# Rescheduling of the RWKV block's manually ordered section: value-weight splitting and key-rate work moved between PE, DVE and Activation

A Trainium2 kernel in Tile, reviewed for correctness before it was run.

## The reference

~~~python
import math
import jax, jax.numpy as jnp
from jax import lax
import numpy as np
D_MODEL = 1024
BATCH = 1
SEQ = 256
DEPTH = 2
N_HEADS = 16
HEAD_DIM = D_MODEL // N_HEADS
MOBA_BLOCK = 256
MOBA_TOPK = 3
Q_CHUNK = 32
ROPE_THETA = 10000.0
RWKV_HEAD = 64
RWKV_HEADS = D_MODEL // RWKV_HEAD
DECAY_LORA = 64
AAA_LORA = 64
GATE_LORA = 128
LNX_EPS = 64e-5
D_FF = ((8 * D_MODEL // 3 + 127) // 128) * 128
CONV_WIDTH = 3
N_MIXERS = 2
N_ATTN_LAYERS = (DEPTH + N_MIXERS - 1) // N_MIXERS
N_RWKV_LAYERS = DEPTH // N_MIXERS
RMS_EPS = 1e-6
kernel_name = 'moba_rwkv7_convffn_hybrid'
def rms_norm(x, g):
    xf = x.astype(jnp.float32)
    y = xf * lax.rsqrt(jnp.mean(xf * xf, axis=-1, keepdims=True) + RMS_EPS)
    return (y * g.astype(jnp.float32)).astype(x.dtype)
def rope_tables(seq):
    inv = 1.0 / (ROPE_THETA ** (jnp.arange(0, HEAD_DIM, 2, dtype=jnp.float32) / HEAD_DIM))
    ang = jnp.arange(seq, dtype=jnp.float32)[:, None] * inv[None, :]
    ang = jnp.concatenate([ang, ang], axis=-1)
    return jnp.cos(ang), jnp.sin(ang)
def apply_rope(t, cos, sin):
    half = HEAD_DIM // 2
    rot = jnp.concatenate([-t[..., half:], t[..., :half]], axis=-1)
    return t * cos.astype(t.dtype) + rot * sin.astype(t.dtype)
def moba_attention(x, w_qkv, w_o, cos, sin):
    B, S, D = x.shape
    H, Dh = N_HEADS, HEAD_DIM
    qkv = x @ w_qkv
    q, k, v = jnp.split(qkv, 3, axis=-1)
    to_heads = lambda t: t.reshape(B, S, H, Dh).transpose(0, 2, 1, 3)
    q = apply_rope(to_heads(q), cos, sin)
    k = apply_rope(to_heads(k), cos, sin)
    v = to_heads(v)
    scale = 1.0 / math.sqrt(Dh)
    nb = -(-S // MOBA_BLOCK)
    pad = nb * MOBA_BLOCK - S
    kb = jnp.pad(k, ((0, 0), (0, 0), (0, pad), (0, 0))).reshape(B, H, nb, MOBA_BLOCK, Dh)
    vb = jnp.pad(v, ((0, 0), (0, 0), (0, pad), (0, 0))).reshape(B, H, nb, MOBA_BLOCK, Dh)
    kmean = jnp.mean(kb.astype(jnp.float32), axis=3)
    gate = jnp.einsum('bhsd,bhnd->bhsn', q.astype(jnp.float32), kmean)
    qblk = jnp.arange(S) // MOBA_BLOCK
    past = jnp.arange(nb)[None, :] < qblk[:, None]
    gate = jnp.where(past, gate, -jnp.inf)
    k_sel = min(MOBA_TOPK, nb)
    _, gidx = lax.top_k(gate, k_sel)
    gvalid = gidx < qblk[:, None]
    bi = jnp.arange(B)[:, None, None, None]
    hi = jnp.arange(H)[None, :, None, None]
    def chunk(c):
        s0 = c * Q_CHUNK
        qc = lax.dynamic_slice_in_dim(q, s0, Q_CHUNK, axis=2)
        idc = lax.dynamic_slice_in_dim(gidx, s0, Q_CHUNK, axis=2)
        vdc = lax.dynamic_slice_in_dim(gvalid, s0, Q_CHUNK, axis=2)
        kg = kb[bi, hi, idc]
        vg = vb[bi, hi, idc]
        s_sel = jnp.einsum('bhqd,bhqjtd->bhqjt', qc, kg) * scale
        s_sel = jnp.where(vdc[..., None], s_sel, -jnp.inf)
        s_sel = s_sel.reshape(B, H, Q_CHUNK, k_sel * MOBA_BLOCK)
        own = s0 // MOBA_BLOCK
        ko = lax.dynamic_index_in_dim(kb, own, axis=2, keepdims=False)
        vo = lax.dynamic_index_in_dim(vb, own, axis=2, keepdims=False)
        s_own = jnp.einsum('bhqd,bhtd->bhqt', qc, ko) * scale
        qpos = s0 + jnp.arange(Q_CHUNK)
        kpos = own * MOBA_BLOCK + jnp.arange(MOBA_BLOCK)
        s_own = jnp.where(kpos[None, :] <= qpos[:, None], s_own, -jnp.inf)
        s_all = jnp.concatenate([s_sel, s_own], axis=-1).astype(jnp.float32)
        p = jax.nn.softmax(s_all, axis=-1).astype(v.dtype)
        p_sel = p[..., :k_sel * MOBA_BLOCK].reshape(B, H, Q_CHUNK, k_sel, MOBA_BLOCK)
        p_own = p[..., k_sel * MOBA_BLOCK:]
        return (jnp.einsum('bhqjt,bhqjtd->bhqd', p_sel, vg)
                + jnp.einsum('bhqt,bhtd->bhqd', p_own, vo))
    out = lax.map(chunk, jnp.arange(S // Q_CHUNK))
    out = out.transpose(1, 0, 3, 2, 4).reshape(B, S, D)
    return out @ w_o
def rwkv7_time_mix(x, mu, w_rkv, w0, w1, w2, a0, a1, a2, g1, g2, k_k, k_a, r_k,
                   lnx_w, lnx_b, w_o):
    B, S, D = x.shape
    H, N = RWKV_HEADS, RWKV_HEAD
    f32 = jnp.float32
    x_prev = jnp.pad(x[:, :-1], ((0, 0), (1, 0), (0, 0)))
    xx = x_prev - x
    xr, xw, xk, xv, xa, xg = [x + xx * mu[n] for n in range(6)]
    rkv = jnp.einsum('nbsd,nde->nbse', jnp.stack([xr, xk, xv]), w_rkv)
    r, k, v = rkv[0], rkv[1], rkv[2]
    w = -jax.nn.softplus(-(w0 + jnp.tanh(xw @ w1) @ w2).astype(f32)) - 0.5
    decay = jnp.exp(-jnp.exp(w))
    a = jax.nn.sigmoid((a0 + (xa @ a1) @ a2).astype(f32))
    g = jax.nn.sigmoid(xg @ g1) @ g2
    heads = lambda t: t.astype(f32).reshape(B, S, H, N)
    r, k, v, decay, a = heads(r), heads(k), heads(v), heads(decay), heads(a)
    kk = k * k_k.astype(f32).reshape(H, N)
    kk = kk / jnp.maximum(jnp.sqrt(jnp.sum(kk * kk, axis=-1, keepdims=True)), 1e-12)
    k = k * (1.0 + (a - 1.0) * k_a.astype(f32).reshape(H, N))
    def step(state, inp):
        r_t, w_t, k_t, v_t, kk_t, a_t = inp
        sa = jnp.einsum('bhvk,bhk->bhv', state, -kk_t)
        state = (state * w_t[:, :, None, :]
                 + sa[..., None] * (kk_t * a_t)[:, :, None, :]
                 + v_t[..., None] * k_t[:, :, None, :])
        y = jnp.einsum('bhvk,bhk->bhv', state, r_t)
        return state, y
    tm = lambda t: jnp.swapaxes(t, 0, 1)
    _, y = lax.scan(step, jnp.zeros((B, H, N, N), f32),
                    (tm(r), tm(decay), tm(k), tm(v), tm(kk), tm(a)))
    y = jnp.swapaxes(y, 0, 1)
    mean = jnp.mean(y, axis=-1, keepdims=True)
    var = jnp.mean(jnp.square(y - mean), axis=-1, keepdims=True)
    yn = ((y - mean) * lax.rsqrt(var + LNX_EPS)).reshape(B, S, D)
    yn = yn * lnx_w.astype(f32) + lnx_b.astype(f32)
    bonus = (jnp.sum(r * k * r_k.astype(f32), axis=-1, keepdims=True) * v).reshape(B, S, D)
    return ((yn + bonus).astype(x.dtype) * g) @ w_o
def conv_ffn(x, w_gate, w_up, conv_w, conv_b, w_down):
    gt = x @ w_gate
    gt = lax.conv_general_dilated(
        gt, conv_w[:, None, :].astype(gt.dtype), window_strides=(1,),
        padding=[(CONV_WIDTH - 1, 0)], dimension_numbers=('NWC', 'WIO', 'NWC'),
        feature_group_count=gt.shape[-1]) + conv_b
    return (jax.nn.silu(gt) * (x @ w_up)) @ w_down
def setup_inputs(seed: int = 0) -> dict:
    key = jax.random.key(seed)
    ks = iter(jax.random.split(key, 40))
    nrm = lambda shape, s: jax.random.normal(next(ks), shape, jnp.float32) * s
    D, F, H, N = D_MODEL, D_FF, RWKV_HEADS, RWKV_HEAD
    NA, NR = N_ATTN_LAYERS, N_RWKV_LAYERS
    return {
        'x': nrm((BATCH, SEQ, D), 1.0),
        'norm_mix': 1.0 + nrm((DEPTH, D), 0.02),
        'norm_ffn': 1.0 + nrm((DEPTH, D), 0.02),
        'norm_final': 1.0 + nrm((D,), 0.02),
        'attn_w_qkv': nrm((NA, D, 3 * D), D ** -0.5),
        'attn_w_o': nrm((NA, D, D), D ** -0.5),
        'rwkv_mu': jax.random.uniform(next(ks), (NR, 6, D), jnp.float32),
        'rwkv_w_rkv': nrm((NR, 3, D, D), D ** -0.5),
        'rwkv_w0': -1.0 + nrm((NR, D), 0.5),
        'rwkv_w1': nrm((NR, D, DECAY_LORA), D ** -0.5),
        'rwkv_w2': nrm((NR, DECAY_LORA, D), 0.5 * DECAY_LORA ** -0.5),
        'rwkv_a0': nrm((NR, D), 0.1),
        'rwkv_a1': nrm((NR, D, AAA_LORA), D ** -0.5),
        'rwkv_a2': nrm((NR, AAA_LORA, D), 0.5 * AAA_LORA ** -0.5),
        'rwkv_g1': nrm((NR, D, GATE_LORA), D ** -0.5),
        'rwkv_g2': nrm((NR, GATE_LORA, D), GATE_LORA ** -0.5),
        'rwkv_k_k': 0.85 + nrm((NR, D), 0.05),
        'rwkv_k_a': 1.0 + nrm((NR, D), 0.05),
        'rwkv_r_k': nrm((NR, H, N), 0.1),
        'rwkv_lnx_w': 1.0 + nrm((NR, D), 0.02),
        'rwkv_lnx_b': nrm((NR, D), 0.02),
        'rwkv_w_o': nrm((NR, D, D), D ** -0.5),
        'ffn_w_gate': nrm((DEPTH, D, F), D ** -0.5),
        'ffn_w_up': nrm((DEPTH, D, F), D ** -0.5),
        'ffn_conv_w': nrm((DEPTH, CONV_WIDTH, F), CONV_WIDTH ** -0.5),
        'ffn_conv_b': nrm((DEPTH, F), 0.02),
        'ffn_w_down': nrm((DEPTH, F, D), F ** -0.5),
    }
def reference(x, norm_mix, norm_ffn, norm_final, attn_w_qkv, attn_w_o,
              rwkv_mu, rwkv_w_rkv, rwkv_w0, rwkv_w1, rwkv_w2, rwkv_a0, rwkv_a1,
              rwkv_a2, rwkv_g1, rwkv_g2, rwkv_k_k, rwkv_k_a, rwkv_r_k,
              rwkv_lnx_w, rwkv_lnx_b, rwkv_w_o,
              ffn_w_gate, ffn_w_up, ffn_conv_w, ffn_conv_b, ffn_w_down):
    S = x.shape[1]
    cos, sin = rope_tables(S)
    h = x
    for i in range(DEPTH):
        xn = rms_norm(h, norm_mix[i])
        j = i // N_MIXERS
        if i % N_MIXERS == 0:
            h = h + moba_attention(xn, attn_w_qkv[j], attn_w_o[j], cos, sin)
        else:
            h = h + rwkv7_time_mix(
                xn, rwkv_mu[j], rwkv_w_rkv[j], rwkv_w0[j], rwkv_w1[j], rwkv_w2[j],
                rwkv_a0[j], rwkv_a1[j], rwkv_a2[j], rwkv_g1[j], rwkv_g2[j],
                rwkv_k_k[j], rwkv_k_a[j], rwkv_r_k[j], rwkv_lnx_w[j], rwkv_lnx_b[j],
                rwkv_w_o[j])
        h = h + conv_ffn(rms_norm(h, norm_ffn[i]), ffn_w_gate[i], ffn_w_up[i],
                         ffn_conv_w[i], ffn_conv_b[i], ffn_w_down[i])
    return rms_norm(h, norm_final)
_first_inputs = setup_inputs
def setup_inputs(seed=0):
    import zlib
    import numpy as np
    out = dict(_first_inputs(seed))
    spreads = {}
    factors = {'norm_mix': 2.684,
     'norm_final': 9.023,
     'rwkv_k_k': 37.85,
     'rwkv_lnx_w': 25.426,
     'rwkv_lnx_b': 25.843,
     'ffn_conv_b': 3.569,
     'norm_ffn': 4.052}
    for name, (base, spread) in spreads.items():
        noise = np.random.default_rng([zlib.crc32(name.encode()), seed]).standard_normal(out[name].shape)
        drawn = base * np.exp(spread * noise) if base else spread * noise
        out[name] = __import__('jax').numpy.asarray(drawn.astype(out[name].dtype))
    for name, factor in factors.items():
        out[name] = (out[name] * factor).astype(out[name].dtype)
    return out
_narrow_inputs = setup_inputs
def setup_inputs(seed=0):
    out = dict(_narrow_inputs(seed))
    wider = {'norm_final': 3.38, 'rwkv_k_k': 4.82, 'rwkv_lnx_w': 3.63, 'rwkv_lnx_b': 3.68}
    for name, times in wider.items():
        mean = out[name].mean()
        out[name] = (mean + times * (out[name] - mean)).astype(out[name].dtype)
    return out
_drawn_inputs = setup_inputs
def setup_inputs(seed=0):
    import zlib
    import numpy as np
    out = dict(_drawn_inputs(seed))
    spreads = {}
    factors = {}
    for name, (base, spread) in spreads.items():
        noise = np.random.default_rng([zlib.crc32(name.encode()), seed]).standard_normal(out[name].shape)
        drawn = base * np.exp(spread * noise) if base else spread * noise
        out[name] = __import__('jax').numpy.asarray(drawn.astype(out[name].dtype))
    for name, factor in factors.items():
        out[name] = (out[name] * factor).astype(out[name].dtype)
    return out
~~~

## The kernel before

This version passed the check below.

Parts that the change does not touch are left out, as marked.

~~~python
import math
from contextlib import ExitStack, nullcontext
from itertools import chain
import concourse.bass as bass
import concourse.tile as tile
from concourse import mybir
F32 = mybir.dt.float32
F32R = mybir.dt.float32r
I32 = mybir.dt.int32
AF = mybir.ActivationFunctionType
OP = mybir.AluOpType
AX = mybir.AxisListType.X
S, D, H, N, FF = 256, 1024, 16, 64, 2816
KT, FT, C = D // 128, FF // 128, 128
NB = 17
RMS_EPS, LNX_EPS = 1e-6, 64e-5
DEC = math.exp(-0.5)
NEG = -1e30
VEC = {}
_o = 0
for _n, _w in (("mix0", 8), ("mix1", 8), ("ffn0", 8), ("ffn1", 8), ("final", 8), ("mu", 48), ("w0", 8), ("a0", 8),
               ("k_k", 8), ("k_a", 8), ("r_k", 8), ("lnx_w", 8), ("lnx_b", 8), ("cw0", 66), ("cw1", 66),
# ... lines 23 to 25 left out
NVEC = _o
CON = {}
# ... lines 28 to 32 left out
NCON = _o
class Ring:
    def __init__(self, tl, n, width):
        self.tl, self.n, self.w, self.i = tl, n, width, 0
    def next(self):
        i = self.i % self.n
        self.i += 1
# ... lines 40 to 51 left out
class Trunk:
    def __init__(self, ctx, tc, a):
        self.tc, self.nc, self.a = tc, tc.nc, a
        nc = self.nc
        pool = lambda n, b, **k: ctx.enter_context(tc.tile_pool(name=n, bufs=b, **k))
# ... lines 57 to 62 left out
        self.h = self.cst.tile([128, KT, S], F32, name="h")
        self.con = self.cst.tile([128, NCON], F32, name="con")
        self.vec = self.cst.tile([128, NVEC], F32, name="vec")
        self.eps = self.cst.tile([128, 3], F32, name="eps")
# ... lines 67 to 70 left out
    def b(self, shape, dt=F32, name="b"):
        return self.bp.tile(shape, dt, name=name, tag="b")
    def acc(self, shape):
        return self.psum.tile(shape, F32, name="acc", tag="acc")
    def pt(self, shape):
        return self.psum.tile(shape, F32, name="pt", tag="pt", bufs=2)
    def pu(self, shape):
        return self.psum.tile(shape, F32, name="pu", tag="pu", bufs=2)
    def t1(self, name="t1"):
        return self.wk.tile([128, S], F32, name=name, tag="t1", bufs=6)
    def t2(self, name="t2"):
        return self.wk.tile([128, 2, S], F32, name=name, tag="t2", bufs=3)
# ... lines 83 to 88 left out
    def raw(self):
        return self.rawp.tile([128, 1024], F32, name="raw")
# ... lines 91 to 108 left out
    def begin(self, gname, split=True, tok=False):
        self.g, self.tok = gname, tok
        self.ss = self.wk.tile([128, S], F32, name="ss")
# ... lines 112 to 116 left out
    def finish(self, kt):
# ... lines 118 to 129 left out
        else:
            self.s7 = self.wk.tile([128, S], F32, name="s7", bufs=1)
# ... lines 132 to 134 left out
    def rstd_tok(self):
# ... lines 136 to 142 left out
        r = self.wk.tile([128, 2], F32, name="rtok")
# ... lines 144 to 179 left out
    def start(self):
        nc, a = self.nc, self.a
        self.table(AF.Sqrt, self.eps)
        nc.sync.dma_start(self.vec, a["vec"])
        self.begin("mix0", tok=True)
        self.wq = self.pieces(a["wqkv"], 24, fine=1)
        self.first = []
        for lo, n in ((0, 1), (1, 1), (2, 2), (4, 2), (6, 2)):
            nc.sync.dma_start(self.h[:, lo:lo + n], a["x"][:, lo:lo + n])
            for kt in range(lo, lo + n):
                self.finish(kt)
            if lo in (0, 2, 4):
                self.first.append(next(self.wq))
        nc.sync.dma_start(self.con, a["con"])
    def attention(self, nxt="ffn0"):
        nc = self.nc
        xhi, xlo = self.xhi, self.xlo
        V = self.b([128, 2, D], name="V")
# ... lines 198 to 202 left out
        qk = {}
        rt = cs = None
        def unit(g, t):
            ps = [self.acc([128, 512]) for _ in range(2)]
            for kp in range(4):
                hi, lo = first.pop(0) if first else next(wq)
                for k2 in range(2):
                    kt = 2 * kp + k2
# ... lines 211 to 217 left out
            if rt is None:
                rt = self.rstd_tok()
                self.table(AF.Exp, rt)
                cs = self.wk.tile([128, 2, 2, 64], F32, name="cs", bufs=1)
                for tt in range(2):
                    for i, n in enumerate(("cos", "sin")):
                        nc.vector.tensor_scalar(cs[:, tt, i], self.c(n, tt * 64, 64), rt[:, tt:tt + 1], None,
                                                op0=OP.mult)
            if t == 0:
                qk[g] = self.b([128, 2, 4, S], name="qk")
            if t == 2:
                for tt in range(2):
                    nc.scalar.activation(V[:, tt, g * 512:g * 512 + 512], ps[tt], AF.Copy, scale=rt[:, tt:tt + 1])
                return
            rot = []
            for tt in range(2):
                src = ps[tt].rearrange("p (h d) -> p h d", d=64)
                at, bt = rope.next(), rope.next()
                av, bv = (z.rearrange("p (h d) -> p h d", d=64) for z in (at, bt))
                bc = lambda i, lo, n: cs[:, tt, i, None, lo:lo + n].to_broadcast([128, 8, n])
                nc.vector.tensor_mul(av, src, bc(0, 0, 64))
                nc.vector.tensor_mul(bv[:, :, :32], src[:, :, 32:], bc(1, 0, 32))
                nc.vector.tensor_mul(bv[:, :, 32:], src[:, :, :32], bc(1, 32, 32))
                nc.vector.tensor_add(at, at, bt)
                rot.append(at)
            for tt in range(2):
                tp = self.pu([128, 4, 128])
                for j in range(4):
                    nc.tensor.transpose(tp[:, j], rot[tt][:, j * 128:j * 128 + 128], self.c("ident"))
                nc.scalar.copy(qk[g][:, t, :, tt * 128:tt * 128 + 128], tp)
        def soft(j):
            q, k = (qk[j // 4][:, i, j % 4] for i in range(2))
            half = [slice(64 * e, 64 * e + 64) for e in range(2)]
            sc = [self.pt([128, 3, 128]) for _ in range(2)]
            for e, o in enumerate(half):
                nc.tensor.matmul(sc[e][:, 0], lhsT=q[o, :128], rhs=k[o, :128], start=True, stop=True)
            for e, o in enumerate(half):
                nc.tensor.matmul(sc[e][:, 1:], lhsT=q[o, 128:], rhs=k[o], start=True, stop=True)
            sm, p = (z.next().rearrange("p (e t) -> p e t", e=2) for z in (smr, pr))
            for e in range(2):
                nc.vector.tensor_add(sm[:, e], sc[e].rearrange("p a b -> p (a b)"), self.c("amask", 0, 384))
            st = self.wk.tile([128, 4, 2, 2], F32, name="st", bufs=4)
            part = (slice(0, 128), slice(128, 384))
            for i, w in enumerate(part):
                nc.vector.tensor_reduce(st[:, 0, :, i], sm[:, :, w], axis=AX, op=OP.max)
            nc.vector.tensor_scalar(st[:, 1], st[:, 0], -0.125, None, op0=OP.mult)
            for e in range(2):
                for i, w in enumerate(part):
                    nc.scalar.activation(p[:, e, w], sm[:, e, w], AF.Exp, scale=0.125, bias=st[:, 1, e, i:i + 1],
                                         accum_out=st[:, 2, e, i:i + 1])
            yield
            yield
            nc.vector.reciprocal(st[:, 3], st[:, 2])
            for e in range(2):
                for i, w in enumerate(part):
                    nc.vector.tensor_scalar(p[:, e, w], p[:, e, w], st[:, 3, e, i:i + 1], None, op0=OP.mult)
                tp = self.pu([128, 3, 128])
                for i in range(3):
                    nc.tensor.transpose(tp[:, i], p[:, e, i * 128:i * 128 + 128], self.c("ident"))
                hd = 2 * j + e
                nc.scalar.copy(ptb[hd // 5][:, hd % 5], tp.rearrange("p a b -> p (a b)"))
            if j == H // 2 - 1:
                self.table(AF.Sqrt, p[:, 1])
        def mix(kt):
            po = self.pu([128, S])
            for e in range(2):
                hd, o = 2 * kt + e, slice(64 * e, 64 * e + 64)
# ... lines 285 to 296 left out
        def early():
            for _ in range(13):
                yield
            for kt in range(4):
                z.append(mix(kt))
                yield
        oh = self.b([128, KT, S], F32R, "oh")
        ol = self.b([128, KT, S], F32R, "ol")
        weave(chain.from_iterable((soft(j), iter(())) for j in range(H // 2)), units, early())
        wo = self.out_proj(self.pieces(self.a["wo0"], KT, own=4), nxt)
        next(wo)
        for kt in range(KT):
            if kt >= 4:
                z.append(mix(kt))
            wo.send(z[kt])
    def ffn(self, l, nxt, split=True, ahead=iter(())):
        nc = self.nc
        xhi, xlo = self.xhi, self.xlo
        rs = self.wk.tile([128, S], F32, name="rs", bufs=1)
        nc.scalar.copy(rs, self.rstd())
        gb = self.b([128, 3, 2, S + 2], name="gb")
        nc.gpsimd.memset(gb[:, :, :, 0:2], 0.0)
# ... lines 319 to 321 left out
        for f in range(FT):
            ps = self.acc([128, 2, S])
            for u in range(2):
                hi, lo = next(w)
                for kt in range(KT):
                    k = slice(kt * 128, kt * 128 + 128)
                    self.mm3(ps[:, u], hi[:, k], lo[:, k], xhi[:, kt], xlo[:, kt], kt == 0, kt == 7)
            g = gb[:, f % 3]
            nc.vector.tensor_mul(g[:, :, 2:], ps, rs[:, None, :].to_broadcast([128, 2, S]))
            cw = lambda i: self.v(f"cw{l}", f * 3 + i)
            t = tmp.next()
            nc.scalar.activation(t, g[:, 0, 2:], AF.Identity, scale=cw(2), bias=self.v(f"cb{l}", f))
            nc.vector.scalar_tensor_tensor(t, g[:, 0, 1:S + 1], cw(1), t, op0=OP.mult, op1=OP.add)
            nc.vector.scalar_tensor_tensor(t, g[:, 0, 0:S], cw(0), t, op0=OP.mult, op1=OP.add)
# ... lines 336 to 342 left out
        for fo in range(KT):
            ps = self.acc([128, S])
            for f in range(FT):
                if blk % 8 == 0:
                    hi, lo = next(w)
                    if blk % 16 == 8 and blk >= 16:
                        next(ahead, None)
                k = slice(blk % 8 * 128, blk % 8 * 128 + 128)
                blk += 1
# ... lines 352 to 355 left out
    def keys_ahead(self):
        self.wvs, self.wv = [], self.pieces(self.a["wv"], KT, lead=1, after=True)
        for w in self.pieces(self.a["wk"], KT, own=KT, after=True):
            self.ahead.append(w)
            yield
        self.wvs.append(next(self.wv))
        yield
    def rwkv(self, nxt="ffn1"):
# ... lines 364 to 366 left out
        headr = self.wk.tile([128, 128], F32R, name="headr", bufs=1)
        nc.gpsimd.tensor_copy(headr, self.c("head"))
        wk = self.ahead
        l1 = self.b([128, 2, KT, 128], name="l1")
        nc.sync.dma_start(l1[:, 0], a["w1a1"])
        nc.sync.dma_start(l1[:, 1], a["g1"])
        l1m = self.b([128, KT, 128], name="l1m")
        for o, n in ((0, 1), (64, 4)):
            m = self.vec[:, VEC["mu"] + n * 8:VEC["mu"] + n * 8 + 8, None]
            nc.vector.tensor_mul(l1m[:, :, o:o + 64], l1[:, 0, :, o:o + 64], m.to_broadcast([128, KT, 64]))
        omk = self.wk.tile([128, KT], F32, name="omk", bufs=1)
        nc.vector.tensor_scalar(omk, self.vec[:, VEC["k_a"]:VEC["k_a"] + KT], -1.0, 1.0, op0=OP.mult, op1=OP.add)
        rs = self.rstd()
        self.table(AF.Sigmoid, rs)
# ... lines 381 to 388 left out
        def mix2(x, n, kt):
            t = self.t1("mx")
            return mix(t, n, kt), *self.split_act(x[0][:, kt], x[1][:, kt], t)
        pwa, pg = self.pt([128, S]), self.pu([128, S])
        def lora(kt):
            nc.vector.scalar_tensor_tensor(xn[:, kt, 1:], self.h[:, kt], self.v("mix1", kt), rs,
# ... lines 395 to 404 left out
            f = slice(fo * 128, fo * 128 + 128)
            for kt in kts:
                self.mm3(pk[fo // 2][:, fo % 2], wk[kt][0][:, f], wk[kt][1][:, f], xk[0][:, kt], xk[1][:, kt],
                         kt == 0 and fo % 2 == 0, kt == 7)
        KK = self.b([128, KT, S], name="KK")
        A = self.b([128, KT, S], name="A")
        cm = self.b([128, KT, 2, C + 1], name="cm")
        KE = self.b([128, KT, S], name="KE")
        E2 = self.b([128, KT, 2, C], name="E2")
        E1, E2f = cm, E2.rearrange("p k c t -> p k (c t)")
        Bh, Kt, Kh = A, KK, KE
        xv = hilo()
        l2 = self.b([128, 2, D], name="l2")
        nc.sync.dma_start(l2[:, 0], a["w2a2"])
        nc.sync.dma_start(l2[:, 1], a["g2"])
        lt = self.wk.tile([128, S], F32, name="lt", bufs=1)
        gt = self.wk.tile([128, S], F32, name="gt", bufs=1)
        mid = self.wk.tile([128, KT, 2], F32, name="mid", bufs=1)
        fac = self.wk.tile([128, KT], F32, name="fac", bufs=1)
        two = [slice(2 * p, 2 * p + 2) for p in range(4)]
        def rates(p):
            pw, pa = self.pt([128, 2, S]), self.pu([128, 2, S])
            for e in range(2):
                f = slice((2 * p + e) * 128, (2 * p + e) * 128 + 128)
                mm(pw[:, e], lhsT=l2[:64, 0, f], rhs=lt[:64], start=True, stop=True)
                mm(pa[:, e], lhsT=l2[64:, 0, f], rhs=lt[64:], start=True, stop=True)
            sg = [self.t1("sg") for _ in range(2)]
            for e in range(2):
                fo = 2 * p + e
                nc.scalar.activation(sg[e], pw[:, e], AF.Sigmoid, bias=self.v("w0", fo))
                nc.scalar.activation(A[:, fo], pa[:, e], AF.Sigmoid, bias=self.v("a0", fo))
            return sg
        def decays(p, sg):
            j = two[p]
            for e in range(2):
                fo = 2 * p + e
                for c in range(2):
                    nc.vector.tensor_tensor_scan(cm[:, fo, c, 1:], self.c("ones"), sg[e][:, c * C:c * C + C], 0.0,
                                                 op0=OP.mult, op1=OP.add)
                nc.scalar.activation(KE[:, fo], A[:, fo], AF.Identity, scale=self.v("k_a", fo),
                                     bias=omk[:, fo:fo + 1])
            nc.vector.tensor_copy(mid[:, j], cm[:, j, :, C // 2])
            nc.vector.tensor_sub(cm[:, j], cm[:, j], mid[:, j, :, None].to_broadcast([128, 2, 2, C + 1]))
            nc.vector.tensor_add(fac[:, j], cm[:, j, 0, C], mid[:, j, 1])
        def powers(p):
            j = two[p]
            nc.scalar.activation(E2[:, j], cm[:, j, :, 1:], AF.Exp, scale=DEC)
            nc.scalar.activation(cm[:, j], cm[:, j], AF.Exp, scale=-DEC)
        def rated(p):
            nc.vector.tensor_mul(A[:, two[p]], A[:, two[p]], E2f[:, two[p]])
        def sums(dst, x):
            for e in range(2):
                for tt in range(2):
                    mm(dst[:, tt, 2 * e:2 * e + 2], lhsT=x[:, e, tt * 128:tt * 128 + 128], rhs=sel,
                       start=True, stop=True, skip_group_check=True)
        def spread(ps, r):
            for e in range(4):
                for tt in range(2):
                    mm(ps[e % 2 * 64:e % 2 * 64 + 64, e // 2, tt * 128:tt * 128 + 128],
                       lhsT=r[:, tt, e:e + 1].to_broadcast([128, 64]), rhs=ident, start=True, stop=True,
                       skip_group_check=True)
        sqs, rns = {}, {}
        def square_keys(p):
            nc.scalar.copy(KK[:, two[p]], pk[p])
            sqs[p] = self.t2("sq")
            for e in range(2):
                fo = 2 * p + e
                nc.scalar.activation(sqs[p][:, e], KK[:, fo], AF.Square, scale=self.v("k_k", fo))
        def key_norms(p):
            pn = self.pt([128, 2, 4])
            sums(pn, sqs[p])
            rns[p] = self.wk.tile([128, 2, 4], F32, name="rn")
            nc.scalar.activation(rns[p], pn, AF.Sqrt)
        def rates_of_keys(p):
            nc.vector.tensor_mul(KE[:, two[p]], KE[:, two[p]], KK[:, two[p]])
        def inverse_norms(p):
            nc.vector.tensor_scalar(rns[p], rns[p], 1e-12, None, op0=OP.max)
            nc.vector.reciprocal(rns[p], rns[p])
        def directions(p):
            j = two[p]
            ps = self.pu([128, 2, S])
            spread(ps, rns[p])
            for e in range(2):
                fo = 2 * p + e
                nc.vector.scalar_tensor_tensor(KK[:, fo], KK[:, fo], self.v("k_k", fo), ps[:, e],
                                               op0=OP.mult, op1=OP.mult)
            nc.vector.tensor_mul(A[:, j], A[:, j], KK[:, j])
            kk = KK[:, j].rearrange("p k (c t) -> p k c t", c=2)
            nc.vector.tensor_mul(kk, kk, E1[:, j, :, :C])
        def prod(dst, mask, x, y, q, new):
            ps = [n([128, 4, 128]) for n in new]
            for i in range(4):
                j, t = 2 * q + i // 2, slice(i % 2 * C, i % 2 * C + C)
                for e in range(2):
                    o = slice(64 * e, 64 * e + 64)
                    mm(ps[e][:, i], lhsT=x[o, j, t], rhs=y[o, j, t], start=True, stop=True)
            for e in range(2):
                if mask is None:
                    nc.scalar.copy(dst[e], ps[e])
                else:
                    m = self.c(mask).bitcast(I32)[:, None, :].to_broadcast([128, 4, 128])
                    nc.vector.copy_predicated(dst[e], m, ps[e])
        def at(k, c):
            return k // 4 * 8 + k % 2 * 4 + k // 2 % 2 * 2 + c
        def four(x, q):
            return [x[q // 2][:, i:i + 4] for i in (q % 2 * 8, q % 2 * 8 + 4)]
        def square(zero=True):
            t = [self.b([128, 16, 128], name="sqr") for _ in range(2)]
            if zero:
                for z in t:
                    nc.gpsimd.memset(z, 0.0)
            return t
        TT = square(False)
        VB = self.b([128, 2, D], name="VB")
        vps = {}
        def values(i, h):
            w, kp = i // 4, i % 4
            if kp == 0 and h == 0:
                vps[w] = [self.acc([128, 512]) for _ in range(2)]
            while len(wvs) <= i:
                wvs.append(next(wv))
            hi, lo = wvs[i]
            kt = 2 * kp + h
            f = slice(h * 512, h * 512 + 512)
            for tt in range(2):
                x = slice(tt * 128, tt * 128 + 128)
                self.mm3(vps[w][tt], xv[0][:, kt, x], xv[1][:, kt, x], hi[:, f], lo[:, f], kt == 0, kt == 7)
            if kt == 7:
                for tt in range(2):
                    nc.scalar.copy(VB[:, tt, w * 512:w * 512 + 512], vps[w][tt])
        def half(kt):
            if kt == 0:
                pk.extend(self.acc([128, 2, S]) for _ in range(4))
            for fo in range(KT):
                key(fo, (kt,))
        pend = []
        def mix_a(x, n, kt):
            t = self.t1("mx")
            mix(t, n, kt)
            nc.scalar.copy(x[0][:, kt], t)
            pend.append((x, kt, t))
        def mix_b():
            x, kt, t = pend.pop(0)
            nc.vector.tensor_sub(x[1][:, kt], t, x[0][:, kt].bitcast(F32))
        def mixes(x, n, kts):
            for kt in kts:
                mix_a(x, n, kt)
                while len(pend) > 1:
                    mix_b()
        wv, wvs = self.wv, self.wvs
        rest = range(4, KT)
        def order():
            for kt in range(7):
                lora(kt)
                if kt == 5:
                    mix_a(xk, 2, 0)
            mix_b()
            lora(7)
            nc.scalar.activation(lt[:64], pwa[:64], AF.Tanh)
            nc.scalar.copy(lt[64:], pwa[64:])
            nc.scalar.activation(gt, pg, AF.Sigmoid)
            half(0)
            mixes(xk, 2, (1, 2, 3, 4))
            nc.vector.memset(cm[:, :, :, 0:1], 0.0)
            s0 = rates(0)
            s1 = rates(1)
            half(1)
            mixes(xk, 2, (5,))
            decays(0, s0)
            mixes(xk, 2, (6,))
            decays(1, s1)
            mixes(xk, 2, (7,))
            mix_b()
            s2 = rates(2)
            s3 = rates(3)
            half(2)
            half(3)
            decays(2, s2)
            decays(3, s3)
            self.table(AF.Exp, A[:, 7])
            for p in range(4):
                powers(p)
            nc.scalar.activation(fac, fac, AF.Exp, scale=-DEC)
            self.table(AF.Sqrt, fac)
            key(0, rest)
            key(1, rest)
            square_keys(0)
            rated(0)
            mixes(xv, 3, (0, 1))
            rates_of_keys(0)
            key(2, rest)
            key(3, rest)
            square_keys(1)
            key_norms(0)
            rated(1)
            inverse_norms(0)
            key(4, rest)
            directions(0)
            key(5, rest)
            square_keys(2)
            rates_of_keys(1)
            key_norms(1)
            inverse_norms(1)
            key(6, rest)
            mixes(xv, 3, (2,))
            directions(1)
            key(7, rest)
            square_keys(3)
            rates_of_keys(2)
            rated(2)
            key_norms(2)
            inverse_norms(2)
            mixes(xv, 3, (3,))
            mix_b()
            prod(four(TT, 0), None, Bh, Kt, 0, (self.pt, self.pu))
            values(0, 0)
            directions(2)
            rates_of_keys(3)
            rated(3)
            key_norms(3)
            inverse_norms(3)
            mixes(xv, 3, (4,))
            prod(four(TT, 1), None, Bh, Kt, 1, (self.pt, self.pu))
            values(0, 1)
            directions(3)
            mixes(xv, 3, (5,))
            prod(four(TT, 2), None, Bh, Kt, 2, (self.pt, self.pu))
            values(1, 0)
            mixes(xv, 3, (6, 7))
            mix_b()
            prod(four(TT, 3), None, Bh, Kt, 3, (self.pt, self.pu))
        with tc.manual_schedule(engines={mybir.EngineType.PE, mybir.EngineType.DVE, mybir.EngineType.Activation}):
            order()
        gate = self.wk.tile([128, 3], F32, name="gate", bufs=1)
        ends = (nc.gpsimd.tensor_copy(gate[:, 0:1], KK[:, 6, 0:1]), nc.scalar.copy(gate[:, 1:2], TT[1][:, 0, 0:1]),
                nc.vector.tensor_copy(gate[:, 2:3], rns[3][:, 0, 0:1]))
        late = ExitStack()
        for x in ends:
            late.enter_context(tc.issue_after(x.ins))
        G = self.b([128, KT, S], name="G")
        for p in range(4):
            ps = self.pu([128, 2, S])
            for e in range(2):
                fo = 2 * p + e
                mm(ps[:, e], lhsT=l2[:, 1, fo * 128:fo * 128 + 128], rhs=gt, start=True, stop=True)
            nc.scalar.copy(G[:, 2 * p:2 * p + 2], ps)
        for i in range(3, 2 * KT):
            values(i // 2, i % 2)
        xr = self.b([128, KT, S], name="xr")
        for kt in range(KT):
            mix(xr[:, kt], 0, kt)
        GX = self.b([128, 2, 32, 32], name="GX")
        tm = self.wp.tile([128, 2, 1024], F32, name="whl")[:, 0]
        X = GX[:, 1]
        nc.gpsimd.memset(X, 0.0)
        nc.gpsimd.memset(X.rearrange("p a b -> p (a b)")[:, 0:1024:33], 1.0)
        tg = tm.rearrange("p (a b) -> p a b", b=32)
        for q in range(4):
            r = slice(32 * q, 32 * q + 32)
            nc.scalar.copy(tg[r, :, :16], TT[0][r, :, r].rearrange("p h t -> p t h"))
            nc.vector.tensor_copy(tg[r, :, 16:], TT[1][r, :, r].rearrange("p h t -> p t h"))
        nc.vector.transpose(GX[:, 0], tg)
        for j in range(31):
            n, m = 31 - j, j + 1
            t = tm[:, :n * m].rearrange("p (a b) -> p a b", b=m)
            nc.vector.tensor_mul(t, GX[:, 0, j + 1:, j:j + 1].to_broadcast([128, n, m]),
                                 X[:, j:j + 1, :m].to_broadcast([128, n, m]))
            last = nc.vector.tensor_sub(X[:, j + 1:, :m], X[:, j + 1:, :m], t)
        Rt = self.b([128, KT, 2, C], name="Rt")
        Rtf = Rt.rearrange("p k c t -> p k (c t)")
        nc.gpsimd.memset(Rt[:, :, :, 0:1], 0.0)
        def state():
            PN = self.b([128, 32, 64], name="PN")
            nc.gpsimd.memset(PN, 0.0)
            DT = square()
            for r, o in ((slice(0, 96), 0), (slice(32, 64), 32)):
                nc.vector.transpose(PN[r, :, o:o + 32].rearrange("p h s -> p s h"), X[r].rearrange("p t s -> p s t"))
            td = GX[:, 0]
            nc.vector.transpose(td, X)
            for q in range(4):
                r = slice(32 * q, 32 * q + 32)
                nc.scalar.copy(DT[0][r, :, r].rearrange("p h t -> p t h"), td[r, :, :16])
                nc.vector.tensor_copy(DT[1][r, :, r].rearrange("p h t -> p t h"), td[r, :, 16:])
            def corner32(i):
                z = self.pt([128, 16, 32])
                zs = self.t2("zs").rearrange("p a (b c) -> p (a b) c", c=32)
                for hc in range(16):
                    for b0 in (0, 64):
                        r0, r1 = slice(b0, b0 + 32), slice(b0 + 32, b0 + 64)
                        mm(z[r1, hc], lhsT=TT[i][r0, hc, r1], rhs=PN[r0, 16 * i + hc, :32], start=True, stop=True,
                           skip_group_check=True)
                for b0 in (0, 64):
                    r1 = slice(b0 + 32, b0 + 64)
                    nc.scalar.copy(zs[r1], z[r1])
                yield
                q = self.pu([128, 16, 32])
                for hc in range(16):
                    for b0 in (0, 64):
# ... lines 703 to 711 left out
            def corner64(g):
                i, g8 = g // 2, g % 2 * 8
                z = self.pt([128, 8, 64])
                zs = self.t2("zs").rearrange("p a (b c) -> p (a b) c", c=64)
                for k in range(8):
                    mm(z[64:, k], lhsT=TT[i][:64, g8 + k, 64:], rhs=PN[:64, 8 * g + k], start=True, stop=True,
                       skip_group_check=True)
                nc.scalar.copy(zs[64:], z[64:])
                yield
                q = self.pu([128, 8, 64])
                for k in range(8):
                    mm(q[:64, k], lhsT=zs[64:, k], rhs=DT[i][64:, g8 + k, 64:], start=True, stop=True,
# ... lines 724 to 726 left out
            V = self.b([128, 2, D], name="V")
            for tt in range(2):
                for w in range(2):
                    f = slice(w * 512, w * 512 + 512)
                    v = VB[:, tt, f].rearrange("p (h v) -> p h v", v=64)
                    m = self.wk.tile([128, 8], F32, name="vm")
                    nc.vector.tensor_reduce(m, v, axis=AX, op=OP.add)
                    nc.vector.scalar_tensor_tensor(V[:, tt, f].rearrange("p (h v) -> p h v", v=64),
                                                   m[:, :, None].to_broadcast([128, 8, 64]), -1.0 / N, v,
                                                   op0=OP.mult, op1=OP.add)
            for p in range(4):
                j = slice(2 * p, 2 * p + 2)
                nc.vector.tensor_mul(KE[:, j], KE[:, j], E2f[:, j])
            mt = Ring(self.b([128, 2048], name="mt"), 4, 512)
            nc.gpsimd.memset(mt.tl, 0.0)
            XS = self.b([128, 2, D], name="XS")
            def mv(q):
                m = [mt.next().rearrange("p (a b) -> p a b", a=4) for _ in range(2)]
                prod(m, "lt", Kh, Kt, q, (self.pt, self.pu))
                yield
                ps = self.pt([128, 2, 4, 64])
                for k in range(4):
                    hs = slice((4 * q + k) * 64, (4 * q + k) * 64 + 64)
                    for c in range(2):
                        mm(ps[:, c, k], lhsT=m[k % 2][:, k // 2 * 2 + c], rhs=V[:, c, hs], start=True, stop=True)
                nc.scalar.copy(XS[:, :, 256 * q:256 * q + 256], ps.rearrange("p c e v -> p c (e v)"))
            weave(mv(q) for q in range(4))
            BK = self.b([128, 2, D], name="BK")
            for i, x in enumerate((Bh, Kh)):
                for q in range(2):
                    ps = self.pu([128, 4, 128])
                    for j in range(4):
                        nc.tensor.transpose(ps[:, j], x[:, 4 * q + j, :C], ident)
                    nc.scalar.copy(BK[:, i, q * 512:q * 512 + 512], ps.rearrange("p a b -> p (a b)"))
            U = XS
            S1 = self.wk.tile([128, 8, 64], F32, name="S1", bufs=1)
            def solve(c, q):
                ps = self.pt([128, 8, 64])
                for k in range(8):
                    hd = 8 * q + k
                    mm(ps[:, k], lhsT=DT[q][:, at(k, c)], rhs=XS[:, c, hd * 64:hd * 64 + 64], start=True, stop=True)
                nc.scalar.mul(U[:, c, q * 512:q * 512 + 512], ps.rearrange("p a b -> p (a b)"), -1.0)
            def chunks(q):
                solve(0, q)
                yield
                ps = self.pt([128, 4, 64])
                for k in range(8):
                    hd = 8 * q + k
# ... lines 775 to 777 left out
                nc.vector.tensor_mul(S1[:, 4 * q:4 * q + 4], ps,
                                     fac[:, 4 * q:4 * q + 4, None].to_broadcast([128, 4, 64]))
                yield
                ps = [new([128, 4, 64]) for new in (self.pt, self.pu)]
                for k in range(8):
                    o, j = slice(k % 2 * 64, k % 2 * 64 + 64), 4 * q + k // 2
                    mm(ps[k % 2][:, k // 2], lhsT=Kt[o, j, C:], rhs=S1[o, j], start=True, stop=True)
                xs = XS[:, 1, q * 512:q * 512 + 512].rearrange("p (j e v) -> p j e v", e=2, v=64)
                for e in range(2):
# ... lines 787 to 790 left out
            for p in range(4):
                ps = self.acc([128, 2, S])
                for e in range(2):
                    raw = self.raw()
                    nc.sync.dma_start(raw, a["wr"][p][:, e * 1024:e * 1024 + 1024])
                    for kt in range(KT):
                        mm(ps[:, e], lhsT=raw[:, kt * 128:kt * 128 + 128], rhs=xr[:, kt], start=kt == 0, stop=kt == 7)
                nc.scalar.copy(Rtf[:, 2 * p:2 * p + 2], ps)
            for p in range(4):
                j = slice(2 * p, 2 * p + 2)
                nc.vector.tensor_mul(Rt[:, j], Rt[:, j], E1[:, j, :, 1:])
            RK = square()
            for q in range(4):
                prod(four(RK, q), "le", Kh, Rtf, q, (self.acc, self.acc))
            VT = self.b([128, KT, S], name="VT")
            bon = VT
            for p in range(4):
                j = slice(2 * p, 2 * p + 2)
                ps = self.acc([128, 2, S])
                for e in range(2):
                    fo = 2 * p + e
                    for tt in range(2):
                        nc.tensor.transpose(ps[:, e, tt * 128:tt * 128 + 128], VB[:, tt, fo * 128:fo * 128 + 128], ident)
                nc.scalar.copy(VT[:, j], ps)
                t = self.t2("rk")
                for e in range(2):
# ... lines 817 to 819 left out
                th, tl = (self.wk.tile([128, 2, S], F32R, name=n, tag="t2", bufs=3) for n in ("rkh", "rkl"))
# ... lines 821 to 825 left out
                for fo in (2 * p, 2 * p + 1):
                    nc.vector.scalar_tensor_tensor(bon[:, fo], bon[:, fo], self.v("lnx_b", fo), G[:, fo],
                                                   op0=OP.add, op1=OP.mult)
                    nc.scalar.activation(G[:, fo], G[:, fo], AF.Copy, scale=self.v("lnx_w", fo))
            RB = square()
            for q in range(4):
                prod(four(RB, q), "le", Bh, Rtf, q, (self.acc, self.acc))
            py = [self.acc([128, 2, S]) for _ in range(4)]
            def outs(b):
# ... lines 835 to 848 left out
            wo = self.out_proj(self.pieces(a["wo1"], KT, own=4), nxt)
            next(wo)
            YC = self.b([128, KT, S], name="YC")
            zh, zl = self.b([128, KT, S], F32R, "zh"), self.b([128, KT, S], F32R, "zl")
            def norm(b):
# ... lines 854 to 858 left out
                nc.scalar.activation(sq, py[b], AF.Square)
                nc.scalar.copy(y, py[b])
                yield
                pv = self.pt([128, 2, 4])
                sums(pv, sq)
                rn = self.wk.tile([128, 2, 4], F32, name="rn4")
                nc.scalar.activation(rn, pv, AF.Sqrt, scale=1.0 / N, bias=self.eps[:, 1:2])
                nc.vector.reciprocal(rn, rn)
                yield
                ps = self.pu([128, 2, S])
                spread(ps, rn)
                nc.vector.tensor_mul(y, y, ps)
# ... lines 871 to 878 left out
    def final(self):
        nc = self.nc
        rs = self.rstd()
        for lo, n in ((0, 2), (2, 2), (4, 2), (6, 1), (7, 1)):
            o = self.hg[:, lo:lo + n]
            nc.vector.tensor_mul(o, o, rs[:, None, :].to_broadcast([128, n, S]))
            nc.sync.dma_start(self.a["out"][:, lo:lo + n], o)
def trunk(tc, a):
    with ExitStack() as ctx:
# ... lines 888 to 895 left out
def pack(x, norm_mix, norm_ffn, norm_final, attn_w_qkv, attn_w_o, rwkv_mu, rwkv_w_rkv, rwkv_w0, rwkv_w1, rwkv_w2,
# ... lines 897 to 899 left out
    A = np.asarray
# ... lines 901 to 949 left out
def kernel(**inputs):
# ... lines 951 to 955 left out
    a = {n: nc.dram_tensor(n, z.shape, mybir.dt.from_np(z.dtype), kind="ExternalInput").ap()
         for n, z in arrays.items()}
    a["out"] = nc.dram_tensor("out", (128, KT, S), F32, kind="ExternalOutput").ap()
# ... lines 959 to 964 left out
~~~

## The change

The change rebalances the hand-ordered stretch of `rwkv`. The value-weight pieces after the first no longer come from the `pieces` generator. They are loaded and split by `values_hi` (DMA and Activation copy) and `values_lo` (DVE subtract), placed where those engines have room. The key-rate affine for the last two channel pairs moves from `decays` into a separate `rate_keys` that runs later on Activation, and the `rated` multiplies move earlier on DVE. One more value matmul group, `values(1, 1)`, joins the ordered section, so the loop after it starts at 4.

~~~diff
--- before.py
+++ after.py
@@ -440,13 +440,17 @@
                 fo = 2 * p + e
                 for c in range(2):
                     nc.vector.tensor_tensor_scan(cm[:, fo, c, 1:], self.c("ones"), sg[e][:, c * C:c * C + C], 0.0,
                                                  op0=OP.mult, op1=OP.add)
-                nc.scalar.activation(KE[:, fo], A[:, fo], AF.Identity, scale=self.v("k_a", fo),
-                                     bias=omk[:, fo:fo + 1])
             nc.vector.tensor_copy(mid[:, j], cm[:, j, :, C // 2])
             nc.vector.tensor_sub(cm[:, j], cm[:, j], mid[:, j, :, None].to_broadcast([128, 2, 2, C + 1]))
             nc.vector.tensor_add(fac[:, j], cm[:, j, 0, C], mid[:, j, 1])
+            if p < 2:
+                rate_keys(p)
+        def rate_keys(p):
+            for fo in (2 * p, 2 * p + 1):
+                nc.scalar.activation(KE[:, fo], A[:, fo], AF.Identity, scale=self.v("k_a", fo),
+                                     bias=omk[:, fo:fo + 1])
         def powers(p):
             j = two[p]
             nc.scalar.activation(E2[:, j], cm[:, j, :, 1:], AF.Exp, scale=DEC)
             nc.scalar.activation(cm[:, j], cm[:, j], AF.Exp, scale=-DEC)
@@ -520,10 +524,8 @@
         def values(i, h):
             w, kp = i // 4, i % 4
             if kp == 0 and h == 0:
                 vps[w] = [self.acc([128, 512]) for _ in range(2)]
-            while len(wvs) <= i:
-                wvs.append(next(wv))
             hi, lo = wvs[i]
             kt = 2 * kp + h
             f = slice(h * 512, h * 512 + 512)
             for tt in range(2):
@@ -550,15 +552,29 @@
             for kt in kts:
                 mix_a(x, n, kt)
                 while len(pend) > 1:
                     mix_b()
-        wv, wvs = self.wv, self.wvs
+        wvs = self.wvs
         rest = range(4, KT)
+        raws = {}
+        def values_hi(i):
+            raws[i] = self.raw()
+            t = self.wp.tile([128, 2, 1024], F32R, name="whl")
+            nc.sync.dma_start(raws[i], a["wv"][i // 2][:, i % 2 * 1024:i % 2 * 1024 + 1024])
+            nc.scalar.copy(t[:, 0], raws[i])
+            wvs.append((t[:, 0], t[:, 1]))
+        def values_lo(i):
+            nc.vector.tensor_sub(wvs[i][1], raws[i], wvs[i][0].bitcast(F32))
         def order():
             for kt in range(7):
                 lora(kt)
+                if kt == 2:
+                    values_hi(1)
+                if kt == 4:
+                    values_hi(2)
                 if kt == 5:
                     mix_a(xk, 2, 0)
+            values_hi(3)
             mix_b()
             lora(7)
             nc.scalar.activation(lt[:64], pwa[:64], AF.Tanh)
             nc.scalar.copy(lt[64:], pwa[64:])
@@ -588,52 +604,66 @@
             self.table(AF.Sqrt, fac)
             key(0, rest)
             key(1, rest)
             square_keys(0)
+            values_lo(1)
+            values_lo(2)
             rated(0)
-            mixes(xv, 3, (0, 1))
+            rated(1)
+            rated(2)
+            values_lo(3)
+            mix_a(xv, 3, 0)
+            mix_a(xv, 3, 1)
             rates_of_keys(0)
             key(2, rest)
             key(3, rest)
             square_keys(1)
             key_norms(0)
-            rated(1)
             inverse_norms(0)
+            mix_b()
+            rated(3)
             key(4, rest)
             directions(0)
+            mix_b()
             key(5, rest)
             square_keys(2)
             rates_of_keys(1)
             key_norms(1)
             inverse_norms(1)
             key(6, rest)
-            mixes(xv, 3, (2,))
+            mixes(xv, 3, (2, 3))
             directions(1)
+            mix_b()
             key(7, rest)
             square_keys(3)
+            rate_keys(2)
             rates_of_keys(2)
-            rated(2)
             key_norms(2)
             inverse_norms(2)
-            mixes(xv, 3, (3,))
+            mix_a(xv, 3, 4)
+            values(0, 0)
+            values_hi(4)
+            prod(four(TT, 0), None, Bh, Kt, 0, (self.pt, self.pu))
+            directions(2)
             mix_b()
-            prod(four(TT, 0), None, Bh, Kt, 0, (self.pt, self.pu))
-            values(0, 0)
-            directions(2)
+            rate_keys(3)
             rates_of_keys(3)
-            rated(3)
             key_norms(3)
             inverse_norms(3)
-            mixes(xv, 3, (4,))
+            values(0, 1)
+            mix_a(xv, 3, 5)
+            directions(3)
+            mix_b()
             prod(four(TT, 1), None, Bh, Kt, 1, (self.pt, self.pu))
-            values(0, 1)
-            directions(3)
-            mixes(xv, 3, (5,))
+            values(1, 0)
             prod(four(TT, 2), None, Bh, Kt, 2, (self.pt, self.pu))
-            values(1, 0)
+            values(1, 1)
             mixes(xv, 3, (6, 7))
+            values_hi(5)
             mix_b()
             prod(four(TT, 3), None, Bh, Kt, 3, (self.pt, self.pu))
+            values_lo(4)
+            values_lo(5)
         with tc.manual_schedule(engines={mybir.EngineType.PE, mybir.EngineType.DVE, mybir.EngineType.Activation}):
             order()
         gate = self.wk.tile([128, 3], F32, name="gate", bufs=1)
         ends = (nc.gpsimd.tensor_copy(gate[:, 0:1], KK[:, 6, 0:1]), nc.scalar.copy(gate[:, 1:2], TT[1][:, 0, 0:1]),
@@ -647,9 +677,12 @@
             for e in range(2):
                 fo = 2 * p + e
                 mm(ps[:, e], lhsT=l2[:, 1, fo * 128:fo * 128 + 128], rhs=gt, start=True, stop=True)
             nc.scalar.copy(G[:, 2 * p:2 * p + 2], ps)
-        for i in range(3, 2 * KT):
+        for i in range(4, 2 * KT):
+            if i in (8, 10):
+                values_hi(i // 2 + 2)
+                values_lo(i // 2 + 2)
             values(i // 2, i % 2)
         xr = self.b([128, KT, S], name="xr")
         for kt in range(KT):
             mix(xr[:, kt], 0, kt)
~~~

## The check

The check is the build for the chip, then a run in the instruction-level simulator with its race detector on. The run must end, and the outputs must be finite and agree with the reference within bounds. The ways it can end:

A. it passes
B. a data race: two accesses to the same memory (SBUF, PSUM or DRAM) that nothing orders, a PSUM bank conflict among them
C. a semaphore race: a wait that different increments can meet, or an increment or clear that is not ordered with a wait and can change what the wait sees
D. deadlock or hang: instructions wait on each other for ever, whether the build finds the cycle, the simulator stops, or the run times out
E. NaN or inf turns up in an output or on the way
F. wrong values: finite, but they differ from the reference by more than the check allows
G. a read of memory that was never written or still holds another tile's data, or an access out of bounds
H. the build refuses the kernel: no space, an operand or instruction that the hardware rules do not allow, or a check of the builder such as low-precision accumulation
I. the chip stops the program with an error

## The review, before the run

**Least trusted: `rate_keys(2)` and `rate_keys(3)` against `rated`.** `rate_keys` reads `A` and writes `KE[:, fo] = k_a * A + omk`, with `omk = 1 - k_a`. This is the reference's `1 + (a - 1) * k_a`, so `A` must still hold the plain sigmoid.

`rated(p)` overwrites `A` in place: `nc.vector.tensor_mul(A[:, two[p]], A[:, two[p]], E2f[:, two[p]])`. Before the change, the affine ran inside `decays(p, ...)`, ahead of every `rated`.

Trace per pair in the new `order()`:
- p = 0 and 1: `decays` calls `rate_keys(p)` because `p < 2`. `rated(0)` and `rated(1)` come after `powers`. Correct.
- p = 2: `rated(2)` runs just before `values_lo(3)`. `rate_keys(2)` runs after `square_keys(3)`. It reads `a * E2`.
- p = 3: `rated(3)` runs after the first `mix_b()` of `xv`. `rate_keys(3)` runs after `directions(2)`. It also reads `a * E2`.

Code order defines the data flow. Tile turns the DVE write and the later Activation read into an ordered read-after-write, so no race is reported. The stale-looking value is simply the specified one.

Size of the error: `E2 = exp(DEC * cm)`, with `cm` a running sum of sigmoids centred at mid-chunk. With `w0` near -1 the sigmoid is about 0.27 to 0.3. Then `cm` reaches roughly ±18 and `E2` spans about e^-11 to e^11.

`state()` multiplies `KE` by `E2f` again, so `Kh` carries E2 squared in `kt` 4 to 7, which are heads 8 to 15. That corrupts `mv`, `BK`, `RK` and the state for half the heads. Group norm cannot hide it, because the weighting over source time steps changes.

Finite or not: fast-decaying channels may reach e^25, giving about e^50 for `Kh` and about e^75 in unmasked products. Both stay under fp32's limit near e^88. `y` itself stays near e^25, so its square is finite. Wrong values are likelier than inf.

**Slots.** `wvs[0]` to `wvs[3]` are live together, and raws 1 to 3 are held until `values_lo`. This needs three `whl` slots, for pieces 1 to 3 (piece 0 is the `lead=1` piece of `keys_ahead` and takes none), and three `raw` slots. The pool sizes are in omitted lines, so this suspicion stays open. With fewer slots, Activation would block at `values_hi(3)` before the `Tanh`, and the build would find a deadlock.

With four `whl` slots, `values_hi(4)` takes the fourth and need not wait for `values(0, 1)`. PE still reaches `values(0, 1)`: `prod` takes one `pt` and one `pu`, `directions(2)` the other `pu`, and `key_norms(3)` the other `pt`. `values_hi(5)` follows `values(1, 1)`, the last reader of piece 1.

**Checked and found safe.**
- `wvs` indices: 0 from `keys_ahead`, 1 to 5 in `order`, 6 and 7 at i = 8 and 10. `values(6, 0)` is i = 12 and `values(7, 0)` is i = 14.
- Value groups: (0,0), (0,1), (1,0), (1,1) in order, then `range(4, 16)`. None is missed or repeated, and `start` and `stop` still fall at kt 0 and 7.
- `pend` drains in FIFO order: xv 0, 1, 2, 3, 4, 5, 6, 7. Each is complete before the `values` that reads it.
- PSUM: `vps[0]` takes two `acc` slots after `square_keys(0)` and `square_keys(1)` have copied `pk[0]` and `pk[1]`.
- `rates_of_keys(2)` and `rates_of_keys(3)` still read `KK` before `directions` rewrites it.
- `values_lo` computes raw minus hi, the same split as in `mix_b`. The slice `a["wv"][i // 2]` has the same form as the `wr` loads.
- First-write order of `b` tiles (cm, A, KE, E2, KK, xv, TT) is unchanged.
- An unused prefetch left in the suspended `wv` generator would be harmless.

Chances: A 2%, B 1%, C 1%, D 9%, E 4%, F 79%, G 1%, H 2%, I 1%.

Forecast: F

## The result

The version gave wrong values.

~~~text
output 0 (1, 256, 1024): relative error 1.057e+00 (under 2e-2 is asked for); farthest at (0, 234, 569): 34.317020416259766 for -24.982873916625977
~~~

## Why

**The fault.** The affine for the last two channel pairs was moved past the in-place multiply that destroys its input.

`rate_keys(p)` computes `KE = k_a * A + omk`, with `omk = 1 - k_a`. This equals the reference's `1.0 + (a - 1.0) * k_a` only while `A` holds the plain sigmoid. `rated(p)` ends that state: `nc.vector.tensor_mul(A[:, two[p]], A[:, two[p]], E2f[:, two[p]])`.

In the earlier version the affine ran for every pair inside `decays(p, sg)`, before any `rated`. Now `decays` runs it only under `if p < 2:`. For the other pairs the order in `order()` is:

- p = 2: `rated(2)` stands between `rated(1)` and `values_lo(3)`. `rate_keys(2)` comes later, after `square_keys(3)`.
- p = 3: `rated(3)` stands just before `key(4, rest)`. `rate_keys(3)` comes later, between `directions(2)` and `rates_of_keys(3)`.

Both late calls therefore read `a * E2`. The write on DVE and the read on Activation have a definite order from the code, so there is nothing for the race detector to report. The value read is simply the wrong one.

**How it reaches the output.** `KE` becomes `k_a * a * E2 + (1 - k_a)`. `rates_of_keys` multiplies it by the key, and `state()` multiplies it by `E2f`. So `Kh` for `kt` 4 to 7, heads 8 to 15, holds `(k_a * a * E2² + (1 - k_a) * E2) * k` in place of `(k_a * a + 1 - k_a) * E2 * k`.

`E2` is `exp(DEC * cm)`, with `cm` centred at mid-chunk. At a sigmoid of about 0.28, `cm` runs to about ±18 and `E2` from about e^-11 to e^11. Early tokens of a chunk are then weighted far too little and late ones far too much.

`Kh` feeds `mv`, `BK` and `RK`, so solve, state and outputs of half the heads are wrong. The output projection mixes all heads, so channel 569 in the message does not point at a head. The values stay finite, and the tool reports `relative error 1.057e+00` against the 2e-2 asked for.

`A` itself, used as `Bh`, is not damaged. `rated` and `directions` only multiply it, so their order does not change the product beyond rounding.

**Repair.** None is shown. The smallest is to run each affine before its `rated`. One way is to drop `if p < 2:` so that `decays` calls `rate_keys(p)` for every pair, and to delete the later `rate_keys(2)` and `rate_keys(3)`. Another is to move `rated(2)` below `rate_keys(2)` and `rated(3)` below `rate_keys(3)`; both still precede the `prod` that reads their pair. Either would cure this arithmetic rather than silence the check. Not run.

**Not settled.** No run isolates this fault. The other edits (`values_hi`, `values_lo`, `values(1, 1)`, the new mix order) trace as consistent in the printed code. The body of `pieces` is left out, so the match between its addresses for `wv` and those written in `values_hi` is not proved. A second error there could hide behind the same message.

## On a chip

The chip would give the same kind of wrong result without any error, because the instructions are correctly ordered and compute the wrong expression. This rests on the code alone; no chip run is shown.

## The review in hindsight

The review named both the cause and the letter. The deciding step was tracing `A` per pair through the new `order()`: "`rated(p)` overwrites `A` in place", then finding `rate_keys(2)` and `rate_keys(3)` below their `rated` calls. It also saw that the ordering would be honoured, which excluded a race, and bounded the exponents well enough to prefer wrong values to inf.

Two statements were looser than they should be. "`Kh` carries E2 squared" holds only for the `k_a * a` term; the `1 - k_a` term carries a single `E2`, and it dominates where `E2` is tiny. The slice `a["wv"][i // 2]` was listed as safe because it "has the same form as the `wr` loads", but a shared form does not show that it matches what the generator loaded for `wv`.

The slot suspicion it left open is answered by the run: the version built and ended, so the pools sufficed.

## What to carry to other kernels

When a rescheduling change moves a read of a buffer that is updated in place, list every in-place write to that buffer and check which version the moved read now sees, for each trip separately. Automatic dependency tracking keeps conflicting accesses in the order in which the code is written; it cannot tell that a different version was meant, and a race detector has nothing to report for accesses that are ordered. A split such as `if p < 2:` deserves special care, because the early trips can stay correct while the late ones break, as here.
